# A change to a kernel

A Trainium2 kernel in raw Bass. Each change is traced through the code before it is run; then its result is given, and at the end why.

## The inputs

From the reference program:

~~~python
D_MODEL = 1024
BATCH = 1
SEQ = 256
DEPTH = 1
HG_HEADS = 4
HG_KDIM = 128
HG_VDIM = 128
HG_KWIDTH = HG_HEADS * HG_KDIM
HG_WIDTH = HG_HEADS * HG_VDIM
DA_HEADS = 4
DA_HEAD_DIM = 64
DA_WIDTH = DA_HEADS * 2 * DA_HEAD_DIM
MIX_WIDTH = HG_WIDTH + DA_WIDTH
IN_SIZES = (HG_KWIDTH, HG_KWIDTH, HG_WIDTH, HG_WIDTH, DA_WIDTH, DA_WIDTH, DA_WIDTH)
IN_WIDTH = sum(IN_SIZES)
D_FF = -(-8 * D_MODEL // (3 * 256)) * 256
CHUNK = 64
Q_BLOCK = 128
EPS = 1e-6
N_MOD = 6
GLA_HEADS = 4
GLA_DK = 128
GLA_DV = 256
GLA_QK = GLA_HEADS * GLA_DK
GLA_V = GLA_HEADS * GLA_DV
GLA_GATE_RANK = 16
GLA_GATE_TEMP = 16.0
RET_HEADS = 4
RET_DK = 256
RET_DV = 512
RET_QK = RET_HEADS * RET_DK
RET_V = RET_HEADS * RET_DV
ROPE_BASE = 10000.0
IN_SPLITS = (GLA_QK, GLA_QK, GLA_V, GLA_V, GLA_GATE_RANK, RET_QK, RET_QK, RET_V, RET_V, D_MODEL, D_MODEL)
D_IN = sum(IN_SPLITS)
N_GROUPS = 4
EXPERTS_PER_GROUP = 8
N_EXPERTS = N_GROUPS * EXPERTS_PER_GROUP
TOP_K_IN_GROUP = 2
EXPERT_HIDDEN = 512
def setup_inputs(seed=0):
    out = dict(first_inputs(seed))
    for name, value in second_inputs(seed + 1).items():
        if name != "x":
            out[name + "_2"] = value
    return out
def setup_inputs(seed=0):
    import zlib
    import numpy as np
    out = dict(_drawn_inputs(seed))
    spreads = {}
    factors = {'hgrn_gnorm_w': 3.169,
     'diff_lambda_k1': 5.668,
     'diff_lambda_q2': 5.68,
     'diff_subln_w': 7.13,
     'norm2_w': 5.772,
     'gla_norm_w_2': 11.398,
     'ret_norm_w_2': 11.847,
     'router_group_b_2': 9.086,
     'norm_ffn_w_2': 3.438,
     'router_expert_b_2': 8.0}
    for name, (base, spread) in spreads.items():
        noise = np.random.default_rng([zlib.crc32(name.encode()), seed]).standard_normal(out[name].shape)
        drawn = base * np.exp(spread * noise) if base else spread * noise
        out[name] = __import__('jax').numpy.asarray(drawn.astype(out[name].dtype))
    for name, factor in factors.items():
        out[name] = (out[name] * factor).astype(out[name].dtype)
    return out
~~~

## The kernel

This version passes the check below. Parts that the changes do not touch are left out, as marked.

~~~python
import numpy as np
from contextlib import ExitStack
import concourse.bass as bass
from concourse import mybir
from concourse.alu_op_type import AluOpType as ALU
F32 = mybir.dt.float32
F32R = mybir.dt.float32r
I32 = mybir.dt.int32
U32 = mybir.dt.uint32
ACT = mybir.ActivationFunctionType
AXX = mybir.AxisListType.X
P = 128
T = 256
TT = T // P
D = 1024
KC = D // P
# ... lines 17 to 28 left out
SLOT = KC * 256
ARENA = 23824
# ... lines 31 to 33 left out
ROWS = dict(b_ada=0, norm1=48, norm2=56, mixn=64, ffnn=72, fin1=80, lb0=88, lb1=92, gn=96,
# ... lines 35 to 38 left out
    def wait_ge(self, sem, value):
        if value > self.met.get(sem.num, 0):
            self.eng.wait_ge(sem, value)
            self.met[sem.num] = value
class Gemm:
    def __init__(self, name, src, xbase, kc=KC, cols=512, tok=False, parts=1, part=0, xo=0, step=1, evac="a"):
        self.name, self.src, self.xbase, self.kc, self.cols, self.tok = name, src, xbase, kc, cols, tok
        self.parts, self.part, self.xo, self.step, self.evac = parts, part, xo, step, evac
# ... lines 47 to 49 left out
        rows = SLOT // cols * P
# ... lines 51 to 53 left out
        self.banks, self.freed = [], []
def weave(mains, *lanes):
    n, live = 0, list(lanes)
    def turn(n):
        for lane in list(live):
            if n is None or lane[0] <= n:
                try:
                    next(lane[1])
                except StopIteration:
                    live.remove(lane)
    turn(-1)
    for m in mains:
        for _ in m:
            turn(n)
            n += 1
    while live:
        turn(None)
def run(steps):
    for _ in steps:
        pass
def build(nc, a, out):
    ctx = ExitStack()
    with ctx:
        def sem(name):
            return ctx.enter_context(nc.semaphore(name))
        def sb(name, shape, dt=F32, ctx=ctx):
            return ctx.enter_context(nc.sbuf_tensor(name, shape, dt))
        arena = sb("arena", [P, ARENA])
        class Region:
            def __init__(self, start=0):
                self.at = start
            def take(self, shape, dt=F32):
                n = int(np.prod(shape[1:]))
                v = arena[0:shape[0], self.at:self.at + n]
                self.at += n
                assert self.at <= ARENA, self.at
                if dt != F32:
                    v = v.bitcast(dt)
                if len(shape) == 3:
                    v = v.rearrange("p (a b) -> p a b", a=shape[1])
                elif len(shape) == 4:
                    v = v.rearrange("p (a b c) -> p a b c", a=shape[1], b=shape[2])
                return v
        base_slots = sb("weights", [P, RING, SLOT])
        ident = sb("ident", [P, P])
        ones = sb("ones", [P, P])
        pcol = sb("pcol", [P, P])
        hT = sb("hT", [P, KC, T])
        modc = sb("modc", [P, 48])
        scl = sb("scl", [P, 16])
        lamrow = sb("lamrow", [1, 4, 64])
        lams = sb("lams", [1, 8])
        chainm = sb("chainm", [P, HEADS * T])
        maskf = sb("masks", [P, (len(LEVELS) - 1) * P])
        masks = maskf[:, :].bitcast(U32).rearrange("p (l t) -> p l t", l=len(LEVELS) - 1)
# ... lines 109 to 114 stand in the diff
        eps2 = sb("eps2", [P, 1])
        split_memory = ctx.enter_context(ExitStack())
        XH = sb("XH", [P, KC, T], F32R, ctx=split_memory)
        XL = sb("XL", [P, KC, T], F32R, ctx=split_memory)
        WHL = sb("WHL", [P, UNITS, 2, UNIT], F32R, ctx=split_memory)
        bank = [ctx.enter_context(nc.psum_tensor(f"bank{i}", [P, 512], F32)) for i in range(8)]
        early = Region()
# ... lines 122 to 128 stand in the diff
        hf = b1.take([P, HEADS, T])
        hg = hf
        aq, ak = (b1.take([P, HEADS, T]) for _ in range(2))
# ... lines 132 to 134 left out
        class Gated:
            def __init__(self, sems, base, where, q, k, v, b, dv, escale, oT):
# ... lines 137 to 143 left out
                (self.zero, self.sub, self.exp, self.kmul, self.qmul, self.score, self.mask, self.av, self.out, self.sq,
                 self.ss, self.rms, self.rstd) = sems
# ... lines 146 to 162 left out
        HG = Gated(gated_sems, gated_base[0], hst, hq, hk, hv, hb, P, 1.0, mixT)
# ... lines 164 to 227 left out
        pick = [b5.take([P, TT, P]) for _ in range(2)]
        wpick = [b5.take([P, TT, P]) for _ in range(2)]
        assert b5.at <= ARENA - 3 * KC * 512, b5.at
        b6 = Region(2048)
        xgT = [b6.take([P, KC, P]) for _ in range(2)]
        hp = [chainm[:, i * HID:(i + 1) * HID] for i in range(2)]
        hpT = [maskf[:, i * HID:(i + 1) * HID].rearrange("p (k s) -> p k s", k=4) for i in range(2)]
        uTe = hT
# ... lines 236 to 242 stand in the diff
        l0 = pcol[:, ROWS["lb0"]:ROWS["lb0"] + 4]
        l1 = pcol[:, ROWS["lb1"]:ROWS["lb1"] + 4]
        fin8 = pcol[:, ROWS["fin1"]:ROWS["fin1"] + 8]
        mix8 = pcol[:, ROWS["mixn"]:ROWS["mixn"] + 8]
# ... lines 247 to 249 left out
        G = [Gemm("hf", win(1), 0), Gemm("hq", win(0), 0), Gemm("aq", win(4), 0), Gemm("ak", win(5), 0),
             Gemm("av", win(6), 0, tok=True), Gemm("hv", win(2), 0, tok=True), Gemm("hg", win(3), 0),
# ... lines 252 to 273 left out
        by = {g.name: g for g in G}
        class Signals:
            pass
        S = Signals()
        S.res = sem("residual")
# ... lines 279 to 305 left out
        def in_slot(name, i, kc, cols):
            return base_slots[:, slot_of[name, i][0], 0:kc * cols].rearrange("p (k n) -> p k n", k=kc)
        def landed(name, i):
            s, n = slot_of[name, i]
            return s_slot[s], n
# ... lines 311 to 314 left out
        def unit_halves(U):
            g, _ = units[U]
# ... lines 317 to 320 left out
        def x_last(idx):
            for base, name, n in [(78, "br1_1", 8), (70, "br0_1", 8), (62, "bg1", 8), (54, "rg3", 8), (46, "dn2_1", 6),
                                  (40, "dn1_1", 6), (32, "dn0_1", 8), (24, "fu5", 8), (16, "wo0", 4), (8, "hg", 8)]:
                if idx >= base:
                    x = idx - base
# ... lines 326 to 329 left out
        S.w_hi, S.w_lo, S.mm = sem("weights_hi"), sem("weights_lo"), sem("unit_multiplied")
        S.x_hi, S.x_lo = sem("x_hi"), sem("x_lo")
        S.d_ident, S.d_x, S.d_rows, S.d_lam = sem("d_ident"), sem("d_x"), sem("d_rows"), sem("d_lam")
        S.d_masks, S.d_gup, S.d_rotary, S.d_late = sem("d_masks"), sem("d_gup"), sem("d_rotary"), sem("d_late")
# ... lines 334 to 340 stand in the diff
            "scl", "bounds_dve", "bounds_act", "lambda_dve", "lambda_act", "lambda_pe", "chain"))
        S.gate_v, S.gate_a, S.hb = sem("forget_dve"), sem("forget_act"), sem("forget_sum")
        S.subs = sem("subln_scaled")
        (S.da_s, S.da_b, S.da_m, S.da_e, S.da_n, S.da_w, S.da_t, S.da_c, S.da_v, S.da_o, S.da_q, S.da_ss, S.da_r,
         S.da_d) = diff_sems
        S.hg_n, S.hg_g = sem("hg_normed"), sem("hg_gated")
        S.wm = sem("norm_weights")
        S.r1, S.rs2 = sem("first_norm_sum"), sem("second_norm_sum")
        S.u2, S.fin_a, S.fin_v, S.fin = (sem("first_norm_" + n) for n in ("u", "rms", "rstd", "out"))
        S.zz, S.z, S.dec_a, S.dec_v, S.gb = (sem("gla_" + n) for n in (
            "gate_pe", "gate", "decay_act", "decay_dve", "decay_sum"))
        S.oGn = sem("gla_normed")
        S.rot_v, S.rot_a, S.rot_o = (sem("rotary_" + n) for n in ("dve", "act", "pool"))
        class Lane:
            def __init__(self, sems, base):
                (self.score, self.A, self.av, self.out, self.s1, self.mean, self.dev, self.sq, self.s2, self.rms,
                 self.rstd, self.done) = sems[0:12]
# ... lines 358 to 361 left out
        S.g_done = sem("gate_done")
        S.merged, S.xt2, S.xt2c = sem("merged"), sem("h_turned"), sem("h_tokens")
        S.ssq = sem("token_squares")
        S.rn_v, S.rn_a, S.uT, S.uTc, S.lg, S.lgc, S.lgt, S.rt, S.rp, S.posc, S.ex_a, S.ex_b = (
            sem("route_" + n) for n in ("norm_dve", "norm_act", "u_turned", "u_features", "logits", "logits_copy",
                                        "logits_turned", "dve", "places", "place_copy", "exp_group", "exp_second"))
        S.m_slots, S.m_ch, S.m_xa, S.m_xv, S.m_gu, S.m_h1, S.m_h2, S.m_wt, S.m_wc, S.m_cb, S.m_ht, S.m_hc, S.m_dn, S.m_yv, S.m_ya = (
            sem("moe_" + n) for n in ("slots", "chosen", "x_act", "x_dve", "gate_up", "gate", "hidden", "weights_turned",
                                      "weights_copy", "combined", "hidden_turned", "hidden_copy", "down", "y_dve", "y_act"))
        S.ov_v, S.ov_p = sem("over_dve"), sem("over_pe")
        S.acc = sem("moe_added")
        def tensor(e):
            w = Waits(e)
            free = {}
            def clear(b):
                if b in free:
                    w.wait_ge(*free[b])
            def norm_sums(i):
                clear(4)
                for k in range(KC):
                    w.wait_ge(S.consts, 1)
                    w.wait_ge(S.sq, KC * i + k + 1)
                    ins = e.matmul(bank[4][:, 0:T], ones[:, :], scratch[:, k, :], start=k == 0, stop=k == KC - 1,
                                   skip_group_check=True)
                ins.then_inc(S.ss, 1)
# ... lines 387 to 409 stand in the diff
                    w.wait_ge(S.w_lo, g.unit0 + u + 1)
                    hi, lo = unit_halves(g.unit0 + u)
                    for kk in range(g.per):
                        k = u * g.per + kk
                        x = g.xo + k
                        w.wait_ge(S.x_lo, g.xbase + x + 1)
                        for c in range(TT if g.tok else g.cols // P):
                            b = g.banks[c if g.tok else c // 2]
                            for n, (wp, xp) in enumerate(((hi, XH), (hi, XL), (lo, XH))):
# ... lines 419 to 439 left out
            def gated(L, ready, values_ready):
                yield
                n = 0
                for li, m in enumerate(LEVELS):
                    if li == 0:
                        for s in ready:
                            w.wait_ge(*s)
                        Q, K = L.q, L.k
                    else:
                        w.wait_ge(*L.at(L.kmul, li))
                        w.wait_ge(*L.at(L.qmul, li))
                        _, Q, K = L.lev[li % 2]
# ... lines 452 to 487 left out
            def diff():
# ... lines 489 to 577 left out
            def choose(p):
                w.wait_ge(S.m_slots, picked(p))
                w.wait_ge(S.rn_v, 8)
                for half in range(2):
# ... lines 582 to 588 left out
                    free[b] = (S.m_xv if half else S.m_xa, p + 1)
            def combine(p):
                w.wait_ge(S.m_wc, p + 1)
                for n in range(2):
                    w.wait_ge(S.m_ya if n else S.m_yv, p + 1)
                    for j in range(TT):
                        b = 2 * j + n
                        if p == 0:
# ... lines 597 to 629 stand in the diff
            third_sums(range(4, KC))
            run(gemm("gd"))
            run(gemm("gq"))
            w.wait_ge(*by["gd"].freed[0])
            w.wait_ge(S.d_gup, 16)
            for hh in range(2):
                clear(6 + hh)
# ... lines 637 to 657 left out
            for i in range(4):
                j, half = i // 2, i % 2
# ... lines 660 to 688 left out
            for p in range(NPAIR):
                for wi in range(2):
                    b = 4 + wi
                    clear(b)
                    for k in range(KC):
                        half, kk = divmod(k, KC // 2)
# ... lines 695 to 725 left out
                for k in range(4):
                    half, kk = divmod(k, 2)
# ... lines 728 to 739 left out
        def scalar(e):
            w = Waits(e)
            split = [0]
            def split_to(n):
                for U in range(split[0], min(n, len(units))):
                    g, u = units[U]
                    w.wait_ge(*landed(g.name, u // 2))
                    if U >= UNITS:
                        w.wait_ge(S.mm, U - UNITS + 1)
                    e.activation(unit_halves(U)[0], unit_weights(g, u), ACT.Copy).then_inc(S.w_hi, 1)
                    split[0] = U + 1
            def gemm(name, evac=None, before=None):
                g = by[name]
                split_to(g.unit0 + 2)
                for u in range(g.nu):
                    U = g.unit0 + u
                    split_to(U + 3 if u == g.nu - 1 else min(U + 3, g.unit0 + g.nu))
                    if u == g.nu // 2 - 1:
                        yield
                if before is not None:
                    before()
                if evac is not None:
                    evac(g)
                yield
            def to_features(dst, base=0, func=ACT.Copy, scale=1.0, after=()):
                def evac(g):
                    for s in after:
                        w.wait_ge(*s)
                    for i, b in enumerate(g.banks):
                        n = min(2, g.cols // P - 2 * i)
                        w.wait_ge(S.mm, g.unit0 + g.nu)
                        e.activation(dst[:, base + 2 * i:base + 2 * i + n, :],
                                     bank[b][:, 0:n * T].rearrange("p (c t) -> p c t", c=n), func,
                                     scale=scale).then_inc(S_ev["a"], 1)
# ... lines 774 to 780 left out
            def to_gate(q0):
                def evac(g):
                    for i, b in enumerate(g.banks):
# ... lines 784 to 787 left out
                        e.activation(gtmp[q % 2], bank[b][:, :], ACT.Silu).then_inc(S_ev["a"], 1)
                return evac
            def split_x(idx, k, src, after, shift=None):
                w.wait_ge(*after)
                if x_last(idx):
                    w.wait_ge(S.mm, x_last(idx))
                if shift is None:
                    e.activation(XH[:, k, :], src, ACT.Copy).then_inc(S.x_hi, 1)
                else:
                    e.activation(XH[:, k, :], src, ACT.Identity, bias=shift).then_inc(S.x_hi, 1)
            def squares(i, k, after):
                w.wait_ge(*after)
                e.activation(scratch[:, k, :], hT[:, k, :], ACT.Square).then_inc(S.sq, 1)
            def norm_rms(i, after):
                w.wait_ge(S.consts, 2)
                e.activation(small[:, 40:41], epsc[:, 0:1], ACT.Sqrt).then_inc(S.sqrt_table, 1)
                for k in range(KC):
                    squares(i, k, after(k))
                w.wait_ge(S.ss, i + 1)
                e.activation(rstd[:, :], bank[4][:, 0:T], ACT.Sqrt, bias=epsc[:, 0:1],
                             scale=1.0 / D).then_inc(S.rms, 1)
# ... lines 809 to 823 stand in the diff
                    E = L.lev[li % 2][0]
                    w.wait_ge(*L.at(L.sub, L.subs_done(li)))
                    e.activation(E, E, ACT.Exp, scale=L.escale).then_inc(L.exp, 1)
                decay(1)
                yield
                for li, m in enumerate(LEVELS):
                    if li + 2 < len(LEVELS):
                        decay(li + 2)
                    if m > 1:
                        yield
                n = min(2, L.NV)
                for i in range(HEADS):
                    w.wait_ge(*L.at(L.av, i + 1))
                    e.activation(L.oT[:, i * L.NV:i * L.NV + n, :],
                                 bank[4 + i % 2][:, 0:n * T].rearrange("p (c t) -> p c t", c=n),
                                 ACT.Copy).then_inc(L.out, 1)
                yield
                for h in range(HEADS):
                    w.wait_ge(*L.at(L.out, HEADS))
                    e.activation(L.squares(h), L.oT[:, h * L.NV:(h + 1) * L.NV, :], ACT.Square).then_inc(L.sq, 1)
                    w.wait_ge(*L.at(L.ss, h + 1))
                    e.activation(L.rs[:, h, :], bank[4 + h % 2][:, 0:T], ACT.Sqrt, bias=epsc[:, 0:1],
                                 scale=1.0 / L.dv).then_inc(L.rms, 1)
                yield
            def diff():
                for step in range(HEADS + 3):
# ... lines 850 to 870 left out
                    for h in {HEADS: (0, 1), HEADS + 1: (2,), HEADS + 2: (3,)}.get(step, ()):
                        w.wait_ge(S.da_ss, h + 1)
                        e.activation(ak[:, h, :], bank[6][:, 0:T], ACT.Sqrt, bias=epsc[:, 0:1],
                                     scale=1.0 / P).then_inc(S.da_r, 1)
# ... lines 875 to 903 left out
            def retention(lane):
                r = R[lane]
                b0, b1_ = 4 + 2 * lane, 5 + 2 * lane
                for i, h in enumerate(range(lane, HEADS, 2)):
# ... lines 908 to 923 left out
                    e.activation(mean[lane], bank[b0][:, 0:T], ACT.Sqrt, bias=epsc[:, 0:1],
                                 scale=1.0 / 512).then_inc(r.rms, 1)
                    yield
            def final_norm():
                w.wait_ge(S.rs2, 1)
                e.activation(r1[:, :], r1[:, :], ACT.Sqrt, bias=epsc[:, 0:1], scale=1.0 / D).then_inc(S.fin_a, 1)
# ... lines 930 to 933 left out
            def evac_res(c):
                def evac(g):
                    for j, b in enumerate(g.banks):
                        w.wait_ge(*g.freed[j])
# ... lines 938 to 940 left out
            def chosen(p):
# ... lines 942 to 944 left out
                e.activation(xgT[p % 2][:, 0:4, :], bank[4][:, :].rearrange("p (k s) -> p k s", k=4),
                             ACT.Copy).then_inc(S.m_xa, 1)
# ... lines 947 to 967 stand in the diff
            run(gemm("hq", to_features(hq)))
            weave([gemm("aq", to_features(aq, scale=0.125)), gemm("ak", to_features(ak)), gemm("av", to_tokens(av)),
                   gemm("hv", to_tokens(hv)), gemm("hg", to_features(hg, func=ACT.Silu, after=[(S.hb, 1)])),
                   out_of_hgrn()],
                  (0, ada(range(4, 10))), (-1, gated(HG)), (4, diff()))
            for k in range(4, KC):
                split_x(8 + k, k, mixT[:, k, :], (S.da_d, 2 * (k - 3)))
            run(gemm("wo1"))
            norm_rms(1, lambda k: (S.res, k + 1))
            norm_split(1, 16, 24)
            def gate_up():
                for i in range(6):
                    yield from gemm(f"fg{i}", to_features(hid, 4 * i, func=ACT.Silu))
                    yield from gemm(f"fu{i}", before=(lambda: split_hid(0, 8)) if i == 5 else None)
# ... lines 982 to 989 left out
            e.activation(r1[:, :], bank[4][:, 0:T], ACT.Copy).then_inc(S.r1, 1)
            w.wait_ge(S.rs2, 1)
            w.wait_ge(S.consts, 3)
            e.activation(rstd[:, :], rstd[:, :], ACT.Sqrt, bias=eps2[:, 0:1], scale=1.0 / D).then_inc(S.rms, 1)
# ... lines 994 to 1000 left out
            for h in range(HEADS):
# ... lines 1002 to 1004 left out
                e.activation(z[:, h, :], bank[6 + h // 2][:, h % 2 * T:(h % 2 + 1) * T], ACT.Identity,
                             bias=col("gkb", h)).then_inc(S.z, 1)
# ... lines 1007 to 1079 left out
        def vector(e):
            w = Waits(e)
            split = [0]
            def split_to(n):
                for U in range(split[0], min(n, len(units))):
                    g, u = units[U]
                    hi, lo = unit_halves(U)
                    w.wait_ge(S.w_hi, U + 1)
                    e.tensor_tensor(lo, unit_weights(g, u), hi, ALU.subtract).then_inc(S.w_lo, 1)
                    split[0] = U + 1
            def gemm(name, evac=None, before=None):
                g = by[name]
                split_to(g.unit0 + 2)
                for u in range(g.nu):
                    U = g.unit0 + u
                    split_to(U + 3 if u == g.nu - 1 else min(U + 3, g.unit0 + g.nu))
                    if u == g.nu // 2 - 1:
                        yield
                if before is not None:
                    before()
                if evac is not None:
                    evac(g)
                yield
            def split_x(idx, k, src, shift=None):
                w.wait_ge(S.x_hi, idx + 1)
                if shift is None:
                    e.tensor_tensor(XL[:, k, :], src, XH[:, k, :], ALU.subtract).then_inc(S.x_lo, 1)
                else:
                    e.scalar_tensor_tensor(out=XL[:, k, :], in0=src, scalar=shift, in1=XH[:, k, :], op0=ALU.add,
                                           op1=ALU.subtract).then_inc(S.x_lo, 1)
            def norm_rstd(i):
                w.wait_ge(S.rms, i + 1)
                e.reciprocal(rstd[:, :], rstd[:, :]).then_inc(S.rstd, 1)
            def norm_apply(i, base, weight, shift):
                w.wait_ge(S.rstd, i + 1)
                w.wait_ge(S.scl, i + 1)
                for k in range(KC + 2):
                    if k < KC:
                        e.scalar_tensor_tensor(out=scratch[:, k, :], in0=hT[:, k, :],
                                               scalar=scl[:, weight + k:weight + k + 1], in1=rstd[:, :],
# ... lines 1120 to 1148 stand in the diff
                    m = LEVELS[li]
                    E, Q, K = L.lev[li % 2]
# ... lines 1151 to 1155 left out
                    b, half = L.b, m // 2
                    vw = lambda x: x[:, :, :].rearrange("p h (g m) -> p (h g) m", m=m)
                    if m <= P:
                        B, Ev = vw(b), vw(E)
                        ref = B[:, :, half - 1:half].broadcast_to([P, HEADS * T // m, half])
                        if m <= CH:
                            e.tensor_tensor(Ev[:, :, half:], B[:, :, half:], ref, ALU.subtract).then_inc(L.sub, 1)
                        else:
                            e.tensor_copy(Ev[:, :, 64:], B[:, :, 64:]).then_inc(L.sub, 1)
                        e.tensor_tensor(Ev[:, :, 0:half], ref, B[:, :, 0:half], ALU.subtract).then_inc(L.sub, 1)
                    else:
                        e.tensor_tensor(L.bl, b[:, :, 63:64], b[:, :, 127:128], ALU.add).then_inc(L.sub, 1)
                        e.tensor_copy(E[:, :, 128:192], b[:, :, 128:192]).then_inc(L.sub, 1)
                        e.tensor_tensor(E[:, :, 192:256], b[:, :, 192:256],
                                        b[:, :, 191:192].broadcast_to([P, HEADS, 64]), ALU.add).then_inc(L.sub, 1)
# ... lines 1171 to 1210 left out
            def diff():
# ... lines 1212 to 1445 left out
                              bank[5][:, :].rearrange("p (k s) -> p k s", k=4)).then_inc(S.m_xv, 1)
# ... lines 1447 to 1472 stand in the diff
            e.reciprocal(mx, mx).then_inc(S.lb_v, 1)
# ... lines 1474 to 1491 stand in the diff
            for h in range(HEADS):
# ... lines 1493 to 1500 left out
            e.tensor_tensor_scan(hb.rearrange("p h t -> p (h t)"), chainm[:, :], hf.rearrange("p h t -> p (h t)"), 0.0,
# ... lines 1502 to 1508 stand in the diff
                                   op1=ALU.mult).then_inc(S.scl, 1)
            for k in range(4, KC):
                split_x(8 + k, k, mixT[:, k, :])
            run(gemm("wo1", residual(16, 0)))
            norm_rstd(1)
            norm_apply(1, 16, 8, 24)
            def gate_up():
                for i in range(6):
                    yield from gemm(f"fg{i}")
                    yield from gemm(f"fu{i}", times_gate(4 * i), before=(lambda: split_hid(0, 8)) if i == 5 else None)
            weave([gate_up()], (4, ada(range(10, 12))))
            e.tensor_tensor(wmix[:, 0, :], fin8, mix8, ALU.mult).then_inc(S.wm, 1)
            e.tensor_tensor(wmix[:, 1, :], fin8, fin8, ALU.mult).then_inc(S.wm, 1)
            for part, (k0, kn) in enumerate([(0, 8), (8, 8), (16, 6)]):
                if part:
                    split_hid(k0, kn)
                for c in range(2):
                    run(gemm(f"dn{part}_{c}", residual(40, 4 * c) if part == 2 else None,
# ... lines 1527 to 1529 left out
            e.scalar_tensor_tensor(out=rstd[:, :], in0=r1[:, :], scalar=EPS, in1=bank[5][:, 0:T], op0=ALU.mult,
                                   op1=ALU.add).then_inc(S.rs2, 1)
            norm_rstd(2)
            w.wait_ge(S.rstd, 3)
            for k in range(KC + 2):
                if k < KC:
                    e.scalar_tensor_tensor(out=scratch[:, k, :], in0=hT[:, k, :], scalar=wmix[:, 0, k:k + 1],
                                           in1=rstd[:, :], op0=ALU.mult, op1=ALU.mult).then_inc(S.u2, 1)
# ... lines 1538 to 1543 left out
            w.wait_ge(*GL.at(GL.rstd, HEADS))
# ... lines 1545 to 1716 left out
                    e.tensor_tensor(o, bank[2 * j + n][:, :], o, ALU.add).then_inc(S.acc, 1)
            w.wait_ge(S.acc, 4)
# ... lines 1719 to 1732 stand in the diff
                e.memset(L.A0[:, :, 0:P], 0.0).then_inc(L.zero, 1)
                e.memset(L.A1, 0.0).then_inc(L.zero, 1)
                for i in range(2):
                    e.memset(L.lev[i][1], 0.0).then_inc(L.zero, 1)
                    e.memset(L.lev[i][2], 0.0).then_inc(L.zero, 1)
                def keys(li):
                    m = LEVELS[li]
                    E, _, K = L.lev[li % 2]
                    w.wait_ge(*L.at(L.zero, 6))
                    w.wait_ge(*L.at(L.exp, li))
                    if m <= P:
                        vw = lambda x: x[:, :, :].rearrange("p h (g m) -> p (h g) m", m=m)[:, :, 0:m // 2]
                        e.tensor_tensor(vw(K), vw(L.k), vw(E), ALU.mult).then_inc(L.kmul, 1)
                    else:
                        e.tensor_tensor(K[:, :, 0:P], L.k[:, :, 0:P], E[:, :, 0:P], ALU.mult).then_inc(L.kmul, 1)
                keys(1)
                yield
                for li, m in enumerate(LEVELS):
                    if li + 2 < len(LEVELS):
                        keys(li + 2)
                    if m > 1:
                        yield
            def rotate():
# ... lines 1756 to 1759 left out
                w.wait_ge(*by["rk1"].freed[1])
# ... lines 1761 to 1766 left out
            for i, n in enumerate(["q1", "k1", "q2", "k2"]):
                e.dma_start(lamrow[:, i, :], a["diff_lambda_" + n]).then_inc(S.d_lam, 16)
            e.memset(chainm[:, :], 1.0).then_inc(S.chain, 1)
            w.wait_ge(S.chain, 1)
# ... lines 1771 to 1780 stand in the diff
            w.wait_ge(S.oGn, 2)
            e.dma_start(posi, a["positions_2"].partition_broadcast(P).rearrange("p o t -> p (o t)")).then_inc(S.d_rotary, 16)
            e.dma_start(theta, a["theta"]).then_inc(S.d_rotary, 16)
            e.dma_start(dec, a["decay"]).then_inc(S.d_rotary, 16)
            run(rotate())
# ... lines 1786 to 1799 left out
            e.dma_start(tri, a["tri"]).then_inc(S.d_late, 16)
            e.dma_start(iota, a["iota"]).then_inc(S.d_late, 16)
# ... lines 1802 to 1813 stand in the diff
                    for i, src in enumerate(g.pieces):
                        s = slot_of[name, i][0]
                        if s in free:
                            w.wait_ge(*free[s])
                        e.dma_start(in_slot(name, i, src.shape[1], g.cols), src).then_inc(s_slot[s], 16)
                        free[s] = (S.w_lo, g.unit0 + min(2 * i + 2, g.nu))
                else:
                    n = int(name[3:])
                    for i in range(2):
                        s = slot_of[name, i][0]
                        if s in free:
# ... lines 1825 to 1831 stand in the diff
                    for half in range(2):
                        for s_ in range(2):
                            x = moe_load(p, wi, half, s_)
# ... lines 1835 to 1841 left out
                            e.dma_start(moe_weights(x, kc // 2, HID if wi < 2 else D),
                                        src[:, half * kc // 2:(half + 1) * kc // 2, :]).then_inc(moe_landed(x)[0], 16)
# ... lines 1844 to 1848 left out
        moe_ring += [(arena[:, ARENA - (6 - i) * SLOT:ARENA - (5 - i) * SLOT], sem(f"arena_slot{i}_loaded"), (S.x_lo, 86), None)
                     for i in range(6)]
        moe_ring += [(late[:, i, :], sem(f"late_slot{i}_loaded"), (S.mm, len(units)), None) for i in range(4)]
# ... lines 1852 to 1856 left out
        def moe_landed(x):
            _, s, _, i = moe_ring[x % len(moe_ring)]
            return s, 16 * (x // len(moe_ring) + 1 + (base_uses[i] if i is not None else 0))
        def moe_released(x):
# ... lines 1861 to 1863 left out
            half, s_ = divmod(rest - 8, 2)
# ... lines 1865 to 1870 left out
        def row_loads(on_act):
            rows = []
            for name, src, n in [("b_ada", a["b_ada"], 48), ("norm1", a["norm1_w"], 8), ("norm2", a["norm2_w"], 8),
                                 ("mixn", a["norm_mix_w_2"], 8), ("ffnn", a["norm_ffn_w_2"], 8),
                                 ("fin1", a["final_norm_w"].rearrange("(o n) -> o n", o=1), 8),
                                 ("lb0", a["hgrn_lb_logits"][0:1], 4), ("lb1", a["hgrn_lb_logits"][1:2], 4),
                                 ("gn", a["hgrn_gnorm_w"], 1), ("subln", a["diff_subln_w"], 1),
# ... lines 1878 to 1884 stand in the diff
            block.sync(sync)
            block.scalar(scalar)
# ... lines 1887 to 1960 left out
def two_pi_parts():
    rest, parts = 2 * np.pi, []
    for bits in (9, 11):
        scale = 2.0 ** (bits - 3)
# ... lines 1965 to 2003 left out
~~~

## The check

Each version is built for the chip and then run in the instruction-level simulator with its race detector on. The run must end, and the outputs must be finite and agree with the reference within bounds. A version can fail by a data race, a semaphore race, a deadlock, NaN or inf, wrong values, a read of memory that it has not written, or a refusal by the build. The simulator fills memory that was never written with NaN and refuses most reads of bytes that still belong to an earlier tile.

## Change 1, to the kernel above

~~~diff
--- before.py
+++ after.py
@@ -109,6 +109,8 @@
         wmix = sb("wmix", [P, 2, KC])
         flag = sb("flag", [P, 1], I32)
         small = sb("small", [P, 64])
+        c32 = sb("c32", [P, KC, 32])
+        fold = sb("fold", [P, 1])
         rstd = sb("rstd", [P, T])
         r1 = sb("r1", [P, T])
         epsc = sb("epsc", [P, 1])
@@ -122,7 +124,8 @@
         prow = early.take([P, P])
         xtok = early.take([P, TT, D])
         scratch = Region(ARENA - 1024 - KC * T).take([P, KC, T])
-        macc = [Region(ARENA - 1024 + 512 * i).take([P, 512]) for i in range(2)]
+        mrow = [Region(ARENA - 1024 + 512 * i).take([P, 512]) for i in range(2)]
+        xmod = Region(P).take([P, KC, T])
         b1 = Region()
         hq, hk, hb = (b1.take([P, HEADS, T]) for _ in range(3))
         hv = b1.take([P, TT, 512])
@@ -236,7 +239,6 @@
         def col(name, k=0):
             r = ROWS[name] + k
             return pcol[:, r:r + 1]
-        cT = small[:, 0:8]
         lbc, oml = small[:, 8:12], small[:, 12:16]
         mx, e0, e1 = small[:, 16:20], small[:, 20:24], small[:, 24:28]
         neglam, subs = small[:, 28:29], small[:, 29:30]
@@ -334,7 +336,7 @@
         LATE = 11 * 16
         S.consts, S.rows_T, S.pcol, S.cT = sem("consts"), sem("rows_T"), sem("pcol"), sem("cT")
         S.xT, S.hT_a, S.hT_v = sem("xT"), sem("hT_by_act"), sem("hT_by_dve")
-        S.ada_v, S.ada_a, S.ada_o, S.ada_p, S.mod = (sem("ada_" + n) for n in ("dve", "act", "pool", "pe", "mod"))
+        S.ada_p, S.ada_a, S.mod, S.xn = (sem(n) for n in ("ada_pe", "ada_act", "ada_mod", "x_normed"))
         S.sqrt_table, S.sq, S.sqw, S.ss, S.rms, S.rstd, S.nrm = (sem("norm_" + n) for n in (
             "table", "squares", "weighed_squares", "sums", "rms", "rstd", "scaled"))
         S.scl, S.lb_v, S.lb_a, S.lam_v, S.lam_a, S.lam_p, S.chain = (sem(n) for n in (
@@ -387,23 +389,27 @@
                 free[4] = (S.rms, i + 1)
             def ada_sum(n):
                 b = 6 + n % 2
-                parts = [in_slot(f"ada{n}", 1, 4, 512)[:, k, :] for k in range(1, 4)]
-                rows = [macc[n % 2]] + (parts if n < 4 else parts[:1])
                 clear(b)
-                w.wait_ge(S.ada_v, 5 * (n + 1))
-                w.wait_ge(S.ada_a, 3 * (n + 1))
-                if n >= 4:
-                    w.wait_ge(S.ada_o, 2 * (n - 3))
+                w.wait_ge(S.cT, 1)
+                for r in range(2):
+                    w.wait_ge(*landed(f"ada{n}", r))
+                    for q in range(4):
+                        ins = e.matmul(bank[b][32 * q:32 * q + 32, :], c32[:, 4 * r + q, :],
+                                       in_slot(f"ada{n}", r, 4, 512)[:, q, :], start=r == 0, stop=r == 1)
+                ins.then_inc(S.ada_p, 1)
+            def ada_turn(n):
+                b = 6 + n % 2
+                w.wait_ge(S.consts, 5)
+                w.wait_ge(S.ada_a, n + 1)
                 for c in range(4):
-                    for i, x in enumerate(rows):
-                        ins = e.matmul(bank[b][:, c * P:(c + 1) * P], x[:, c * P:(c + 1) * P], ones[:, :],
-                                       start=i == 0, stop=i == len(rows) - 1)
+                    ins = e.matmul(bank[b][:, c:c + 1], mrow[n % 2][:, c * P:(c + 1) * P], fold[:, :], start=True,
+                                   stop=True)
                 ins.then_inc(S.ada_p, 1)
                 free[b] = (S.mod, n + 1)
-            def ada(ns):
+            def ada(step, ns):
                 for n in ns:
-                    yield
-                    ada_sum(n)
+                    step(n)
+                    yield
             def gemm(name, before=None):
                 g = by[name]
                 for u in range(g.nu):
@@ -597,33 +603,37 @@
                             clear(b)
                         e.matmul(bank[b][:, :], wpT[p % 2][:, j * P:(j + 1) * P], yo[p % 2][:, n * 512:(n + 1) * 512],
                                  start=p == 0, stop=p == NPAIR - 1, skip_group_check=True).then_inc(S.m_cb, 1)
-            w.wait_ge(S.d_rows, 14 * 16)
             w.wait_ge(S.d_ident, 16)
-            e.transpose(bank[4][:, 0:P], prow, ident[:, :]).then_inc(S.rows_T, 1)
-            free[4] = (S.pcol, 1)
             w.wait_ge(S.d_x, 16)
             for k in range(KC):
-                b = 4 + (1 + k) % 4
+                b = 4 + k % 4
                 clear(b)
                 for j in range(TT):
                     ins = e.transpose(bank[b][:, j * P:(j + 1) * P], xtok[:, j, k * P:(k + 1) * P], ident[:, :])
                 ins.then_inc(S.xT, 1)
                 free[b] = (S.hT_v if k % 2 else S.hT_a, k // 2 + 1)
+            w.wait_ge(S.d_rows, 14 * 16)
+            e.transpose(bank[0][:, 0:P], prow, ident[:, :]).then_inc(S.rows_T, 1)
+            free[0] = (S.pcol, 1)
             norm_sums(0)
             for n in range(4):
                 ada_sum(n)
-            clear(5)
-            w.wait_ge(S.lam_v, 4)
-            e.matmul(bank[5][:, 0:1], ones[0:1, :], lams[0:1, 5:6], start=True, stop=True).then_inc(S.lam_p, 1)
-            free[5] = (S.lam_v, 5)
+                if n == 1:
+                    clear(5)
+                    w.wait_ge(S.lam_v, 4)
+                    e.matmul(bank[5][:, 0:1], ones[0:1, :], lams[0:1, 5:6], start=True, stop=True).then_inc(S.lam_p, 1)
+                    free[5] = (S.lam_v, 5)
+                ada_turn(n)
             run(gemm("hf"))
             run(gemm("hq"))
             weave([gemm(n) for n in ("aq", "ak", "av", "hv", "hg", "wo0")],
-                  (0, ada(range(4, 10))),
-                  (-1, gated(HG, [(S.hb, 1), by["hq"].freed[1]], by["hv"].freed[1])), (4, diff()))
+                  (0, ada(ada_sum, range(4, 10))),
+                  (-1, gated(HG, [(S.hb, 1), by["hq"].freed[1]], by["hv"].freed[1])),
+                  (0, ada(ada_turn, range(4, 10))), (4, diff()))
             run(gemm("wo1"))
             norm_sums(1)
-            weave([gemm(f"f{x}{i}") for i in range(6) for x in "gu"], (4, ada(range(10, 12))))
+            weave([gemm(f"f{x}{i}") for i in range(6) for x in "gu"], (4, ada(ada_sum, range(10, 12))),
+                  (5, ada(ada_turn, range(10, 12))))
             for part in range(3):
                 run(gemm(f"dn{part}_0"))
                 run(gemm(f"dn{part}_1", (lambda: third_sums(range(4))) if part == 2 else None))
@@ -809,15 +819,12 @@
             def norm_split(i, base, shift):
                 for k in range(KC):
                     split_x(base + k, k, scratch[:, k, :], (S.nrm, KC * i + k + 1), modc[:, shift + k:shift + k + 1])
-            def weigh(n):
-                w.wait_ge(S.cT, 1)
-                w.wait_ge(*landed(f"ada{n}", 1))
-                for k in range(5, KC):
-                    x = in_slot(f"ada{n}", 1, 4, 512)[:, k - 4, :]
-                    e.activation(x, x, ACT.Copy, scale=cT[:, k:k + 1]).then_inc(S.ada_a, 1)
+            def ada_row(n):
+                w.wait_ge(S.ada_p, 2 * n + 1)
+                e.activation(mrow[n % 2], bank[6 + n % 2][:, :], ACT.Copy).then_inc(S.ada_a, 1)
             def ada(ns):
                 for n in ns:
-                    weigh(n)
+                    ada_row(n)
                     yield
             def gated(L):
                 def decay(li):
@@ -947,21 +954,27 @@
             e.dma_start(ident[:, :], a["ident"]).then_inc(S.d_ident, 16)
             for dst_, src in row_loads(True):
                 e.dma_start(dst_, src).then_inc(S.d_rows, 16)
-            w.wait_ge(S.pcol, 1)
-            e.activation(cT, pcol[:, ROWS["c"]:ROWS["c"] + 8], ACT.Silu).then_inc(S.cT, 1)
             for k in range(0, KC, 2):
                 w.wait_ge(S.xT, k + 1)
-                e.activation(hT[:, k, :], bank[4 + (1 + k) % 4][:, 0:T], ACT.Copy).then_inc(S.hT_a, 1)
-            weigh(0)
+                e.activation(hT[:, k, :], bank[4 + k % 4][:, 0:T], ACT.Copy).then_inc(S.hT_a, 1)
+            w.wait_ge(S.pcol, 1)
+            e.activation(c32[:, :, :], pcol[:, ROWS["c"]:ROWS["c"] + 8].unsqueeze(2).broadcast_to([P, KC, 32]),
+                         ACT.Silu).then_inc(S.cT, 1)
             norm_rms(0, lambda k: (S.hT_v if k % 2 else S.hT_a, k // 2 + 1))
-            for n in range(1, 4):
-                weigh(n)
+            ada_row(0)
             w.wait_ge(S.lb_v, 3)
             e.activation(small[:, 20:28], small[:, 20:28], ACT.Exp).then_inc(S.lb_a, 1)
             w.wait_ge(S.lam_v, 2)
             e.activation(lams[:, 2:4], lams[:, 0:2], ACT.Exp).then_inc(S.lam_a, 1)
-            split_to(2)
-            norm_split(0, 0, 0)
+            for n in range(1, 4):
+                ada_row(n)
+            w.wait_ge(S.scl, 1)
+            w.wait_ge(S.xn, 2)
+            for k in range(KC):
+                e.activation(XH[:, k, :], scratch[:, k, :], ACT.Identity, bias=modc[:, k:k + 1],
+                             scale=scl[:, k:k + 1]).then_inc(S.x_hi, 1)
+                if k == 0:
+                    split_to(2)
             run(gemm("hf", to_features(hf, func=ACT.Sigmoid)))
             w.wait_ge(S.gate_v, 6)
             e.activation(hf, hf, ACT.Ln).then_inc(S.gate_a, 1)
@@ -1120,29 +1133,14 @@
                                                op0=ALU.mult, op1=ALU.mult).then_inc(S.nrm, 1)
                     if k >= 2:
                         split_x(base + k - 2, k - 2, scratch[:, k - 2, :], modc[:, shift + k - 2:shift + k - 1])
-            def weigh(n):
-                m = macc[n % 2]
-                w.wait_ge(S.cT, 1)
-                if n >= 2:
-                    w.wait_ge(S.ada_p, n - 1)
-                for k in range(5):
-                    x = in_slot(f"ada{n}", k // 4, 4, 512)[:, k % 4, :]
-                    w.wait_ge(*landed(f"ada{n}", k // 4))
-                    if k == 0:
-                        e.tensor_scalar(m, x, cT[:, 0:1], None, ALU.mult).then_inc(S.ada_v, 1)
-                    else:
-                        w.wait_ge(S.ada_v, 5 * n + k)
-                        e.scalar_tensor_tensor(out=m, in0=x, scalar=cT[:, k:k + 1], in1=m, op0=ALU.mult,
-                                               op1=ALU.add).then_inc(S.ada_v, 1)
             def modulation(n):
-                w.wait_ge(S.ada_p, n + 1)
-                e.tensor_tensor(modc[:, 4 * n:4 * n + 4], bank[6 + n % 2][:, 0:512:P], pcol[:, 4 * n:4 * n + 4],
+                w.wait_ge(S.ada_p, 2 * n + 2)
+                e.tensor_tensor(modc[:, 4 * n:4 * n + 4], bank[6 + n % 2][:, 0:4], pcol[:, 4 * n:4 * n + 4],
                                 ALU.add).then_inc(S.mod, 1)
             def ada(ns):
                 for n in ns:
-                    weigh(n)
-                    yield
                     modulation(n)
+                    yield
             def gated(L, ready):
                 n = [0]
                 def decayed(li):
@@ -1447,26 +1445,32 @@
             e.memset(ones[:, :], 1.0).then_inc(S.consts, 1)
             e.memset(epsc[:, :], EPS).then_inc(S.consts, 1)
             e.memset(eps2[:, :], EPS * EPS).then_inc(S.consts, 1)
-            w.wait_ge(S.rows_T, 1)
-            e.tensor_copy(pcol[:, :], bank[4][:, 0:P]).then_inc(S.pcol, 1)
+            e.memset(fold[:, :], 0.0).then_inc(S.consts, 1)
+            w.wait_ge(S.consts, 4)
+            for q in range(4):
+                ins = e.memset(fold[32 * q:32 * q + 1, :], 1.0)
+            ins.then_inc(S.consts, 1)
+            w.wait_ge(S.d_lam, 64)
+            e.tensor_tensor(lamrow[:, 0::2, :], lamrow[:, 0::2, :], lamrow[:, 1::2, :], ALU.mult).then_inc(S.lam_v, 1)
+            w.wait_ge(S.lam_v, 1)
+            e.tensor_reduce(lams[:, 0:2], lamrow[:, 0::2, :], AXX, ALU.add).then_inc(S.lam_v, 1)
             for k in range(1, KC, 2):
                 w.wait_ge(S.xT, k + 1)
-                e.tensor_copy(hT[:, k, :], bank[4 + (1 + k) % 4][:, 0:T]).then_inc(S.hT_v, 1)
-            weigh(0)
-            norm_rstd(0)
-            for n in range(1, 4):
-                weigh(n)
-                modulation(n - 1)
-            modulation(3)
-            w.wait_ge(S.mod, 4)
+                e.tensor_copy(hT[:, k, :], bank[4 + k % 4][:, 0:T]).then_inc(S.hT_v, 1)
+            w.wait_ge(S.rows_T, 1)
+            e.tensor_copy(pcol[:, :], bank[0][:, 0:P]).then_inc(S.pcol, 1)
             w.wait_ge(S.pcol, 1)
-            e.scalar_tensor_tensor(out=scl[:, 0:8], in0=modc[:, 8:16], scalar=1.0,
-                                   in1=pcol[:, ROWS["norm1"]:ROWS["norm1"] + 8], op0=ALU.add,
-                                   op1=ALU.mult).then_inc(S.scl, 1)
             e.tensor_tensor(mx, l0, l1, ALU.max).then_inc(S.lb_v, 1)
             w.wait_ge(S.lb_v, 1)
             e.tensor_tensor(e0, l0, mx, ALU.subtract).then_inc(S.lb_v, 1)
             e.tensor_tensor(e1, l1, mx, ALU.subtract).then_inc(S.lb_v, 1)
+            norm_rstd(0)
+            w.wait_ge(S.rstd, 1)
+            for half in range(2):
+                ks = slice(4 * half, 4 * half + 4)
+                e.tensor_tensor(scratch[:, ks, :], hT[:, ks, :], rstd[:, :].unsqueeze(1).broadcast_to([P, 4, T]),
+                                ALU.mult).then_inc(S.xn, 1)
+            modulation(0)
             w.wait_ge(S.lb_a, 1)
             e.tensor_tensor(mx, e0, e1, ALU.add).then_inc(S.lb_v, 1)
             w.wait_ge(S.lb_v, 4)
@@ -1474,18 +1478,27 @@
             w.wait_ge(S.lb_v, 5)
             e.tensor_tensor(lbc, e0, mx, ALU.mult).then_inc(S.lb_v, 1)
             e.tensor_tensor(oml, e1, mx, ALU.mult).then_inc(S.lb_v, 1)
-            w.wait_ge(S.d_lam, 64)
-            e.tensor_tensor(lamrow[:, 0::2, :], lamrow[:, 0::2, :], lamrow[:, 1::2, :], ALU.mult).then_inc(S.lam_v, 1)
-            w.wait_ge(S.lam_v, 1)
-            e.tensor_reduce(lams[:, 0:2], lamrow[:, 0::2, :], AXX, ALU.add).then_inc(S.lam_v, 1)
             w.wait_ge(S.lam_a, 1)
             e.tensor_tensor(lams[:, 4:5], lams[:, 3:4], lams[:, 2:3], ALU.subtract).then_inc(S.lam_v, 1)
             w.wait_ge(S.lam_v, 3)
             e.tensor_scalar(lams[:, 5:6], lams[:, 4:5], -LAMBDA_INIT, None, ALU.add).then_inc(S.lam_v, 1)
             w.wait_ge(S.lam_p, 1)
             e.tensor_copy(neglam, bank[5][:, 0:1]).then_inc(S.lam_v, 1)
-            split_to(2)
-            norm_apply(0, 0, 0, 0)
+            for n in range(1, 4):
+                modulation(n)
+            w.wait_ge(S.mod, 4)
+            e.scalar_tensor_tensor(out=scl[:, 0:8], in0=modc[:, 8:16], scalar=1.0,
+                                   in1=pcol[:, ROWS["norm1"]:ROWS["norm1"] + 8], op0=ALU.add,
+                                   op1=ALU.mult).then_inc(S.scl, 1)
+            w.wait_ge(S.scl, 1)
+            w.wait_ge(S.xn, 2)
+            for k in range(KC):
+                e.tensor_scalar(xmod[:, k, :], scratch[:, k, :], scl[:, k:k + 1], modc[:, k:k + 1], ALU.mult,
+                                ALU.add).then_inc(S.xn, 1)
+                w.wait_ge(S.xn, 3 + k)
+                split_x(k, k, xmod[:, k, :])
+                if k == 0:
+                    split_to(2)
             run(gemm("hf"))
             w.wait_ge(*by["hf"].freed[1])
             w.wait_ge(S.lb_v, 7)
@@ -1502,7 +1515,7 @@
                                  ALU.mult, ALU.add).then_inc(S.hb, 1)
             run(gemm("hq"))
             weave([gemm("aq"), gemm("ak"), gemm("av"), gemm("hv"), gemm("hg"), out_of_hgrn()],
-                  (0, ada(range(4, 10))), (-1, gated(HG, [(S.hb, 1), by["hq"].freed[1]])), (4, diff()))
+                  (-1, gated(HG, [(S.hb, 1), by["hq"].freed[1]])), (0, ada(range(4, 10))), (4, diff()))
             w.wait_ge(S.mod, 10)
             e.scalar_tensor_tensor(out=scl[:, 8:16], in0=modc[:, 32:40], scalar=1.0,
                                    in1=pcol[:, ROWS["norm2"]:ROWS["norm2"] + 8], op0=ALU.add,
@@ -1719,14 +1732,6 @@
             w.wait_ge(S.ov_v, 11)
         def gpsimd(e):
             w = Waits(e)
-            def ada(ns):
-                for n in ns:
-                    r = [in_slot(f"ada{n}", 1, 4, 512)[:, k, :] for k in range(1, 4)]
-                    w.wait_ge(S.ada_a, 3 * (n + 1))
-                    e.tensor_tensor(r[0], r[0], r[1], ALU.add).then_inc(S.ada_o, 1)
-                    w.wait_ge(S.ada_o, 2 * (n - 4) + 1)
-                    e.tensor_tensor(r[0], r[0], r[2], ALU.add).then_inc(S.ada_o, 1)
-                    yield
             def gated(L, after):
                 for s in after:
                     w.wait_ge(*s)
@@ -1771,10 +1776,7 @@
             e.memset(chainm[:, 0:HEADS * T:CH], 0.0).then_inc(S.chain, 1)
             e.dma_start(masks, a["masks"].bitcast(U32)[:, 0:len(LEVELS) - 1, :]).then_inc(S.d_masks, 16)
             e.dma_start(distc, a["dist"]).then_inc(S.d_masks, 16)
-            weave([(x for x in range(2)) for _ in range(6)],
-                  (0, ada(range(4, 10))), (-1, gated(HG, [])))
-            w.wait_ge(S.x_lo, 24)
-            weave([(x for x in range(24))], (4, ada(range(10, 12))))
+            run(gated(HG, []))
             w.wait_ge(S.x_lo, 54)
             e.dma_start(gup, a["gla_gk_up_2"][0]).then_inc(S.d_gup, 16)
             run(gated(GL, []))
@@ -1802,12 +1804,9 @@
         def sync(e):
             w = Waits(e)
             free = {}
-            e.dma_start(xtok, a["x"][0].rearrange("(i p) d -> p i d", p=P)).then_inc(S.d_x, 16)
             for to, src in row_loads(False):
                 e.dma_start(to, src).then_inc(S.d_rows, 16)
-            w.wait_ge(S.d_rows, 14 * 16)
-            w.wait_ge(S.d_x, 16)
-            w.wait_ge(S.d_ident, 16)
+            e.dma_start(xtok, a["x"][0].rearrange("(i p) d -> p i d", p=P)).then_inc(S.d_x, 16)
             for name in order:
                 if name in by:
                     g = by[name]
@@ -1825,7 +1824,7 @@
                             w.wait_ge(*free[s])
                         src = a["w_ada"][0][i * 512:(i + 1) * 512, n * 512:(n + 1) * 512]
                         e.dma_start(in_slot(name, i, 4, 512), src.rearrange("(k p) n -> p k n", p=P)).then_inc(s_slot[s], 16)
-                        free[s] = (S.ada_p, n + 1)
+                        free[s] = (S.ada_p, 2 * n + 1)
             for p in range(NPAIR):
                 for wi, name in enumerate(("gate", "up", "down")):
                     kc = 4 if name == "down" else KC
@@ -1878,7 +1877,7 @@
                                  ("gkb", a["gla_gk_bias_2"], 4), ("glan", a["gla_norm_w_2"], 2),
                                  ("retn", a["ret_norm_w_2"], 16), ("c", a["c"], 8)]:
                 r = ROWS[name]
-                if (r % 16 == 0) == on_act:
+                if (name not in ("c", "b_ada")) == on_act:
                     rows.append((prow[r:r + n, :], src.rearrange("o (r p) -> (o r) p", p=P)))
             return rows
         with nc.Block() as block:
~~~

### Trace

1. The diff, hunk by hunk.
- Allocation: adds `c32` [P,8,32] and `fold` [P,1] (1,028 bytes per partition). `macc` becomes `mrow` at the same arena columns. `xmod` is placed at arena columns 128..2176. `cT` goes.
- Semaphores: `S.ada_v`, `S.ada_o` go; `S.xn` is new; `S.ada_p` now counts two per n.
- Tensor: `ada_sum` does column-tiled matmuls into bank 6 or 7; `ada_turn` is new; `ada(step, ns)` steps before yielding. The prelude moves the `prow` transpose to bank 0 and input transposes to banks 4 + k % 4. Weave lanes change to sum/turn pairs starting at 0/0 and 4/5.
- Scalar: `weigh` becomes `ada_row`; `norm_split(0, 0, 0)` is replaced by eight Identity activations from `scratch`.
- Vector: `weigh` goes; `modulation` waits `2 * n + 2`; `fold` is built; lambda and bound work moves; `norm_apply(0, 0, 0, 0)` is replaced by `S.xn` work and `xmod`.
- Gpsimd: the ada lane and `x_lo` 24 wait go.
- Sync: `xtok` is loaded last of the early loads, three waits go, slot release becomes `2 * n + 1`.
- `row_loads`: only `c` and `b_ada` stay on sync.

2. Arithmetic of the new modulation. Piece r holds rows 512r + 128q + p, and `c32[:, 4 * r + q, :]` holds that chunk of silu(c), repeated 32 times. Quadrant q of the bank accumulates over r = 0, 1. Does q = 1 with `start=True` damage q = 0? The Trainium skill's PSUM page makes the zero region the bank times the written quadrants, so the four groups are independent. `fold` is 1 at partitions 0, 32, 64, 96, so `ada_turn` adds one row of each quadrant into column c. The value is right, and `bank[...][:, 0:4]` is the matching read. Output starts 0/32/64/96 are legal column tiles.

3. `fold` construction. Vector increments `S.consts` to 4 by the zero memset, waits 4, then issues four memsets, the last carrying increment 5. Only the last signals. The skill calls the Vector queue strict FIFO, with the next unfenced op not starting until the pipe empties. The four targets are disjoint, so the only reader is PE after `w.wait_ge(S.consts, 5)`. No fault is seen here. The older waits on 1, 2, 3 keep their meaning.

4. Prelude banks. k = 0..3 take banks 4..7; k = 4 clears bank 4 by `S.hT_a` 1, k = 7 clears bank 7 by `S.hT_v` 2. `norm_sums(0)` clears 4 by `S.hT_a` 3; sums 0 and 1 clear 6 and 7 by `S.hT_a` 4 and `S.hT_v` 4. Bank 0 is released by `S.pcol` 1. All closed by `clear(b)`.

5. Can the prelude cycle? PE sum 0 gives `S.ada_p` 1; ACT row 0 gives `S.ada_a` 1; turn 0 gives 2; Vector modulation 0 follows. ACT then needs `S.lb_v` 3, issued on Vector before `norm_rstd(0)`. Sum 1 gives 3, then PE waits `S.lam_v` 4. Vector reaches that after `S.lb_a` 1 and `S.lam_a` 1, both issued by ACT before row 1. Vector waits `S.lam_p` 1, PE gives it, turn 1 gives 4, modulation 1 follows. Sum 2 waits `S.mod` 1. Row 3 waits 7, modulation 3 waits 8. Then `scl` gives `S.scl` 1. No cycle.

6. First input split. `xn` reaches 2 by the two half products. ACT writes `XH[k]` from `scratch`; Vector writes `xmod[k]` (`S.xn` 3+k), waits it, waits `S.x_hi` k+1 and writes `XL[k]`. At k = 0 both run `split_to(2)` after their own x step, and Vector's wait on `w_hi` needs ACT's later instruction only, so it proceeds. `xmod` covers `xtok`, whose last reader gave `S.xT` 8, met by Vector's k = 7 wait. The later `hq` write over columns 0..1024 follows the hq multiplies, which wait on `x_lo` 8. Closed.

7. What leaves with the removed `norm_apply(0, 0, 0, 0)`? Its body signals `op0=ALU.mult, op1=ALU.mult).then_inc(S.nrm, 1)` for k = 0..7. In the old code that brought `S.nrm` to 8. The replacement signals `S.xn` and `S.x_lo`, not `S.nrm`. So is any wait still counting those eight? `norm_split` is unchanged: `split_x(base + k, k, scratch[:, k, :], (S.nrm, KC * i + k + 1), ...)`. The call `norm_split(1, 16, 24)` remains, with i = 1: first wait 8 + 0 + 1 = 9, a middle one (k = 4) 13, last 16.

8. The supply of those increments: only `norm_apply(1, 16, 8, 24)` remains. k = 0, 1, 2 bring `S.nrm` to 1, 2, 3. At k = 2 it also calls `split_x(16, 0, ...)`, which waits `S.x_hi` 17. Increment 17 of `x_hi` is ACT's `split_x` for base 16, k = 0, which stands behind `S.nrm` ≥ 9. Vector is stuck at `S.nrm` = 3 and ACT at 9. Even if Vector ran on, it would end at 8. Could a left-out line make up eight? The old bases, 0..8 for i = 0 and 9..16 for i = 1, leave `norm_apply` as the exact source before this point, and the diff adds no other `S.nrm` increment. `w.met` cannot skip the wait either, since ACT's only earlier `S.nrm` waits left with `norm_split(0, 0, 0)`. PE then waits for ever in fg0 on `x_lo` 17. This is a certain deadlock.

9. The rest of the counts for i = 1: `S.sq` still gets 8 from norm 0, `S.ss`, `S.rms`, `S.rstd` get 1, and `S.scl` gets its second increment. Only `S.nrm` lost its base.

10. First weave, ada lanes: both start at 0, so each turn emits sum(n), a gated step, turn(n). `ada_p` alternates 9, 10, 11, ... as the waits assume. Release `2 * n + 1` is the sum's increment, the last read of the slots. Which banks the gated steps use between sum and turn is partly left out.

11. Second weave: lanes at 4 and 5. Main turn 4 emits sum 10 (`ada_p` 21); main turn 5 emits sum 11 (22) and only then turn 10 (23); then turn 11 (24). `modulation(10)` waits 22, which sum 11 satisfies, so Vector may read bank 6 columns 0:4 unordered with turn 10's writes. That is a data race, but it lies in the fg/fu weave, past the second norm.

12. Weighing. Two faults: the `S.nrm` base lost in step 7, and the 4/5 lane skew in step 11. The second needs `sum 11`, emitted after fg0's multiplies, which wait on `x_lo` 17 that never comes. So the deadlock is met first and on every schedule. The forecast is that the run halts at the second norm, with ACT waiting for `S.nrm` 9 and Vector for `S.x_hi` 17.

Verdict before the run: it deadlocks (chance of passing: 2 in 100).

### Result

The version deadlocked.

~~~text
DeadlockException: Deadlock detected!
simulate(): machine quiescent with 24 timeline(s) still parked — deadlock:
  core 0 I-1000: parked on SemWait { wait: SyncWait { sync_type: semaphore, id: 166, ant_name: Some("norm_scaled"), wait_mode: sem_ge_imm, wait_value: Some(9), wait_reg: None }, receive_overhead_ns: 8 }
  core 0 I-130: parked on SemWait { wait: SyncWait { sync_type: semaphore, id: 137, ant_name: Some("weights_lo"), wait_mode: sem_ge_imm, wait_value: Some(40), wait_reg: None }, receive_overhead_ns: 0 }
  core 0 I-2427: parked on SemWait { wait: SyncWait { sync_type: semaphore, id: 139, ant_name: Some("x_hi"), wait_mode: sem_ge_imm, wait_value: Some(17), wait_reg: None }, receive_overhead_ns: 7 }
[cut]
~~~

## Trying a fix

Steps 7 and 8: norm_scaled 9 is ACT's first norm_split(1, 16, 24) wait, x_hi 17 is Vector's split_x(16, 0, ...). The weights_lo 40 wait is likely a consequence; the list is cut. Counting from i - 1 restores the base; step 11's skewed turn lane is mended too.

~~~diff
--- before.py
+++ after.py
@@ -634,5 +634,5 @@
             norm_sums(1)
             weave([gemm(f"f{x}{i}") for i in range(6) for x in "gu"], (4, ada(ada_sum, range(10, 12))),
-                  (5, ada(ada_turn, range(10, 12))))
+                  (4, ada(ada_turn, range(10, 12))))
             for part in range(3):
                 run(gemm(f"dn{part}_0"))
@@ -819,5 +819,5 @@
             def norm_split(i, base, shift):
                 for k in range(KC):
-                    split_x(base + k, k, scratch[:, k, :], (S.nrm, KC * i + k + 1), modc[:, shift + k:shift + k + 1])
+                    split_x(base + k, k, scratch[:, k, :], (S.nrm, KC * (i - 1) + k + 1), modc[:, shift + k:shift + k + 1])
             def ada_row(n):
                 w.wait_ge(S.ada_p, 2 * n + 1)
~~~

ACT now waits for S.nrm 1 to 8, exactly what the remaining norm_apply supplies. With both lanes at 4, PE emits sum 10, turn 10, sum 11, turn 11, so S.ada_p 22 and 24 mark finished turns. PE then waits within turn 4 for ACT's ada_row(10), which needs only sum 10. The remaining risk is a left-out S.nrm user, or a fault past the second norm that the deadlock hid. Chance of passing: 85 in 100.

The patched version passed the check.

The run confirms that the eight waits are met by the increments that remain, and that, with the lane hunk in place, nothing that fails the check is left behind the deadlock; the patched version was not run on a chip. The patch cures the fault. The lane hunk was not tested alone. It gives up the main turn between sum 10 and turn 10. That `weights_lo` 40 is a consequence stays a reading that rests on left-out lines.

## Why change 1 failed

The code gives the rule: a wait's threshold must be reachable from the increments that remain. Before the change, `norm_apply(0, 0, 0, 0)` supplied counts 1 to 8, so a base of `KC * i` was right.

The second fault, found in step 11, has its own rule: a counting wait covers a producer only if the count cannot be reached before that producer is complete. With the lanes at 4 and 5, `S.ada_p` 22 is reached by sum 11 without turn 10.

A chip would hang too, since the Trainium skill's page on debugging hangs lists unsatisfiable semaphore waits as a cause.

The trace in hindsight. The forecast before the run was right, and by the real cause. Steps 7 and 8 decided it.

Step 3 is false in "the next unfenced op not starting until the pipe empties": the Trainium skill's Vector page says that an op that is not held starts earlier. By its model the memsets for q = 1, 2 and 3 are held, since each output starts in another quadrant than the one before; the one for q = 0 stands behind the wait on `S.consts` 4. So the conclusion stands.

Step 1 is false in that `b_ada` stays on sync: its row is 0, so the old test `(r % 16 == 0) == on_act` loaded it from ACT, and the change moves it to sync. The forecast does not rest on this.

Step 8 is false in "0..8 for i = 0": with `KC * i + k + 1` the old waits for i = 0 were for 1 to 8. The count of eight stands.

Step 11's second fault was never run by itself. The patched version does not have it: with both lanes at 4, `S.ada_p` 22 comes from turn 10 and 23 from sum 11. Step 10 left open which banks the gated steps use, on lines left out. The patched version keeps that order in the first weave, and it passed.

To carry over. When a change removes or replaces code that signals a cumulative semaphore, recount every later wait whose threshold includes that code's increments, such as `KC * i + k + 1`.
